# A change to a kernel

A Trainium2 kernel in raw Bass. Each change is traced through the code before it is run; then its result is given, and at the end why.

## The inputs

From the reference program:

~~~python
D_MODEL = 1024
BATCH = 1
SEQ = 512
DEPTH = 2
CTX_LEN = 256
GRID_W = 64
HEAD_DIM = 64
D_MIX = D_MODEL
GROUP_W = D_MIX // 4
Q_BLOCK = 128
ROPE_THETA = 10000.0
NORM_EPS = 1e-6
D_FF = 2816
MLA_HEADS = 4
MLA_Q_RANK = 256
MLA_KV_RANK = 128
MLA_NOPE = 64
MLA_ROPE = 32
MLA_V = 64
RWKV_HEADS = 4
RWKV_N = 64
RWKV_W_LORA = 32
RWKV_A_LORA = 32
RWKV_G_LORA = 64
RWKV_LNX_EPS = 64e-5
NA_HEADS = 4
NA_WIN_R = 8
NA_WIN_C = 16
GQA_Q_HEADS = 4
GQA_KV_HEADS = 2
MLA_COLS = MLA_Q_RANK + MLA_KV_RANK + MLA_ROPE
RWKV_COLS = 3 * GROUP_W + 2 * RWKV_W_LORA + 2 * RWKV_A_LORA + RWKV_G_LORA
NA_COLS = 3 * GROUP_W
GQA_COLS = (GQA_Q_HEADS + 2 * GQA_KV_HEADS) * HEAD_DIM
N_IN_COLS = MLA_COLS + RWKV_COLS + NA_COLS + GQA_COLS
MIX_SPLITS = [MLA_COLS, MLA_COLS + RWKV_COLS, MLA_COLS + RWKV_COLS + NA_COLS]
kernel_name = 'hybrid_parallel_group_diffusion_trunk'
~~~

## The kernel

This version passes the check below. Parts that the changes do not touch are left out, as marked.

~~~python
from contextlib import ExitStack
import numpy as np
import concourse.bass as bass
from concourse import mybir
F32 = mybir.dt.float32
F32R = mybir.dt.float32r
ACT = mybir.ActivationFunctionType
ALU = mybir.AluOpType
AXX = mybir.AxisListType.X
P = 128
D_MODEL, SEQ, CTX, DEPTH, D_FF = 1024, 512, 256, 2, 2816
GRID_W, HEAD = 64, 64
KD = D_MODEL // P
NT = SEQ + CTX
# ... lines 15 to 18 left out
NFH = NF // 2
NTT = NT // P
LT_TILES = SEQ // P
N_MOD = 9 * KD
# ... lines 23 to 26 left out
G_DECAY = float(np.exp(-0.5))
# ... lines 28 to 30 left out
COLS = {}
# ... lines 32 to 35 left out
    COLS[_name] = (_n, _n + _w)
    _n += _w
NCOL = _n
CONSTS = ["ident", "ones", "ones64", "rot_g", "rot_m", "sel_kr", "ident2"]
class Signal:
    def __init__(self, sem, first=0):
        self.sem, self.base = sem, first
    def at(self, n):
        return self.base + n
    def phase_end(self, n):
        self.base += n
def build_trunk(nc, A):
    with ExitStack() as ctx:
# ... lines 49 to 53 left out
        R_T = R_W + 6 * NFH * P * 4
        arena_size = nc.sbuf_usable_end - start
        ctx.enter_context(nc.sbuf_tensor("arena", [P, (arena_size - 64) // 4], F32))
        place = {"T": R_T}
        def at(name, shape, off, dt=F32):
            return nc.alloc_sbuf_tensor_at(name, shape, dt, offset=off)
        def tmp(name, shape, dt=F32):
            n = 4 * int(np.prod(shape[1:]))
            t = at(name, shape, place["T"], dt)
            place["T"] += (n + 31) // 32 * 32
            assert place["T"] <= start + arena_size, (name, place["T"])
            return t
        TOK = NT * 4
# ... lines 67 to 80 left out
        K_ = {n: const[:, i, :] for i, n in enumerate(CONSTS)}
        cols_all = tmp("cols", [P, DEPTH, NCOL])
        mod_all = tmp("mod", [P, DEPTH, 2, N_MOD])
        cols, mod = [cols_all[:, i, :] for i in range(DEPTH)], [mod_all[:, i, :, :] for i in range(DEPTH)]
        moda = tmp("moda", [P, 2, KD])
        small = tmp("small", [P, 16])
        c_raw = tmp("c_raw", [P, KD * 2])
        cond = tmp("cond", [P, 3, KD * 2])
        keep = tmp("keep", [P, KD])
        T0 = place["T"]
        rstd = tmp("rstd", [P, NTX])
        out_sb = [tmp(f"out_sb{i}", [P, NTX]) for i in range(2)]
        gate, glu = out_sb
# ... lines 94 to 102 stand in the diff
        ps = ctx.enter_context(nc.psum_tensor("ps", [P, 8, 512], F32))
        psf = ps[:, :, :].rearrange("p a b -> p (a b)")
        ps_slot = [psf[:, 0:NT], psf[:, 1024:1024 + NT]]
        HALF = SEQ // 2 + 2
# ... lines 107 to 114 left out
        def sem(name, first=0):
            return Signal(ctx.enter_context(nc.semaphore(name)), first)
        raw_loaded = [sem(f"raw_loaded{s}") for s in range(2)]
        hi_ready = [sem(f"w_hi_ready{s}") for s in range(2)]
        lo_ready = [sem(f"w_lo_ready{s}", 1) for s in range(2)]
        block_done = [sem(f"block_done{s}", 1) for s in range(2)]
        evacuated = [sem(f"psum_evacuated{s}", 1) for s in range(2)]
# ... lines 122 to 129 stand in the diff
        sum_ready = sem("sum_of_squares_ready")
        sq_summed, h_squared = sem("h_sq_summed"), sem("h_squared")
        ms_ready, rstd_ready, ln_done = sem("ms_ready"), sem("rstd_ready"), sem("ln_done")
        hn_hi_ready, hn_lo_ready = sem("hn_hi_ready"), sem("hn_lo_ready")
        moda_ready = sem("moda_ready")
        gate_scaled, up_scaled = sem("gate_scaled", 1), sem("up_scaled", 1)
# ... lines 136 to 138 left out
        shifted = [sem(f"out_shifted{s}", 1) for s in range(2)]
        stored = sem("out_stored")
        EPS, LN_Q64, LN_Q96, EPS_KK, EPS_LNX, FOLD, LN_HALF = 0, 1, 2, 3, 4, 5, 7
# ... lines 142 to 148 left out
        def load_block(sp, s, src, kt, use):
            sp.wait_ge(lo_ready[s].sem, lo_ready[s].at(use))
            sp.dma_start(raw[s][:, 0:kt * P], src).then_inc(raw_loaded[s].sem, 16)
# ... lines 152 to 154 left out
        def split_hi(act, s, kt, use):
            act.wait_ge(raw_loaded[s].sem, 16 * use + raw_loaded[s].at(16))
            act.wait_ge(block_done[s].sem, block_done[s].at(use))
            act.activation(w_hi[s][:, 0:kt, :].rearrange("p k n -> p (k n)"), raw[s][:, 0:kt * P],
                           ACT.Copy).then_inc(hi_ready[s].sem, 1)
        def split_lo(dve, s, kt, use):
            dve.wait_ge(hi_ready[s].sem, hi_ready[s].at(use + 1))
            dve.tensor_tensor(w_lo[s][:, 0:kt, :].rearrange("p k n -> p (k n)"), raw[s][:, 0:kt * P],
                              w_hi[s][:, 0:kt, :].rearrange("p k n -> p (k n)").bitcast(F32),
                              ALU.subtract).then_inc(lo_ready[s].sem, 1)
# ... lines 165 to 169 left out
        def product(pe, s, kt, out, mov_hi, mov_lo, nt, tile_ready=None, spans=None, before=0):
            spans = spans or ([(0, 512, 0), (512, NT, 512)] if nt == NT else [(0, 512, 0)])
            for k in range(kt):
                if tile_ready is not None:
                    pe.wait_ge(tile_ready.sem, tile_ready.at(before + k + 1))
# ... lines 175 to 179 left out
            mm.then_inc(block_done[s].sem, 1)
        def stripe_products(pe, out, moving, done):
            for k in range(KD):
                c = 32 * (k % STRIPES)
# ... lines 184 to 202 stand in the diff
                dve.tensor_tensor(mod[l][:, w, j0:j1],
                                  ps[:, bank, 2 * j0:2 * j1].rearrange("p (j w) -> p w j", w=2)[:, w, :],
                                  cols[l][:, a + j0:a + j1], ALU.add).then_inc(mod_ready.sem, 1)
            n += 2
            dve.wait_ge(mod_ready.sem, mod_ready.at(n))
            return n
        FIRST_GROUP = 4
        FIRST_LOADS = ((0, 4), (4, 8), (8, MOD_FIRST))
        def setup():
            n_setup = [0]
            with nc.Block() as block:
                @block.sync
                def _(sp):
                    sp.dma_start(c_raw[:, :], A["cT"]).then_inc(setup_loaded.sem, 16)
# ... lines 217 to 231 stand in the diff
                        pool.tensor_tensor(h_sq[:, :], h[:, k, :], h[:, k, :], ALU.mult).then_inc(h_squared.sem, 1)
                        pool.wait_ge(h_squared.sem, k)
                        pool.wait_ge(sq_summed.sem, k)
                        pool.tensor_tensor(sum_sq[:, 0:NT], sum_sq[:, 0:NT], h_sq[:, :], ALU.add).then_inc(sq_summed.sem, 1)
# ... lines 236 to 238 left out
                def _(act):
                    act.dma_start(h[:, :, :], A["xT"]).then_inc(setup_loaded.sem, 16)
                    act.dma_start(const[:, :, :], A["consts"]).then_inc(setup_loaded.sem, 16)
# ... lines 242 to 247 stand in the diff
                    dve.wait_ge(cond_step.sem, 1)
                    dve.scalar_tensor_tensor(out=cond[:, 1, :], in0=cond[:, 0, :], scalar=1.0, in1=c_raw[:, :],
                                             op0=ALU.add, op1=ALU.mult).then_inc(cond_ready.sem, 1)
                    dve.wait_ge(cond_ready.sem, 1)
                    dve.tensor_scalar(cond[:, 2, :], cond[:, 1, :], 0.5, None, ALU.mult).then_inc(cond_ready.sem, 1)
                    for g in range(MOD_FIRST // FIRST_GROUP):
                        dve.wait_ge(mod_first_ready.sem, g + 1)
                        dve.tensor_copy(mod_row_first[:, g * 512:(g + 1) * 512], ps[:, g, :]).then_inc(mod_copied.sem, 1)
                    dve.wait_ge(mod_turned.sem, MOD_FIRST // FIRST_GROUP)
                    n_setup[0] = mod_finish(dve, 0, 5, 0, MOD_FIRST, 0)
# ... lines 258 to 266 stand in the diff
                                            mod_first_ready)
                    for j in range(MOD_FIRST):
                        if j % FIRST_GROUP == 0:
                            pe.wait_ge(mod_copied.sem, j // FIRST_GROUP + 1)
                        mm = pe.matmul(ps[:, 5, 2 * j:2 * j + 2], mod_row_first[:, j * P:(j + 1) * P],
                                       small[:, FOLD:FOLD + 2], start=True, stop=True)
                        if j % FIRST_GROUP == FIRST_GROUP - 1:
                            mm.then_inc(mod_turned.sem, 1)
            setup_loaded.phase_end(80)
            mod_zeroed.phase_end(1)
            mod_copied.phase_end(MOD_FIRST // FIRST_GROUP)
            mod_turned.phase_end(MOD_FIRST // FIRST_GROUP)
# ... lines 279 to 286 stand in the diff
            a, b = COLS[gain]
            for w in range(2):
                dve.scalar_tensor_tensor(out=moda[:, w, :], in0=mod[l][:, w, (part + 1) * KD:(part + 2) * KD],
                                         scalar=1.0, in1=cols[l][:, a:b], op0=ALU.add,
# ... lines 291 to 294 left out
        def shifts_hi(act, l, part, nt, o=0):
            act.wait_ge(moda_ready.sem, moda_ready.at(2 * o + 2))
            act.activation(hn_hi[:, :, nt:nt + 2], shifts_of(l, part), ACT.Copy).then_inc(hn_hi_ready.sem, 1)
        def shifts_lo(dve, l, part, nt, o=0):
# ... lines 299 to 304 left out
        def gained_hi(act, tile, nt):
            for span, w in tokens_of(nt):
                mm = act.activation(hn_hi[:, bass.ds(tile, 1), span].rearrange("p a t -> p (a t)"),
                                    h[:, bass.ds(tile, 1), span].rearrange("p a t -> p (a t)"), ACT.Identity,
                                    scale=moda[:, w, bass.ds(tile, 1)])
# ... lines 310 to 319 left out
        def rstd_act(act, nt, half):
            act.wait_ge(ms_ready.sem, ms_ready.at(1))
            act.activation(lnv[:, 0:nt].rearrange("p (a t) -> p a t", a=2), sum_view(nt), ACT.Ln,
                           bias=small[:, EPS:EPS + 1], scale=1.0 / D_MODEL).then_inc(ln_done.sem, 1)
            act.wait_ge(ln_done.sem, ln_done.at(1))
            act.activation(rstd[:, 0:nt], lnv[:, 0:nt], ACT.Exp, scale=-0.5,
                           bias=small[:, LN_HALF:LN_HALF + 1] if half else 0.0).then_inc(rstd_ready.sem, 1)
        def sums_pe(pe, nt):
            pe.wait_ge(sum_ready.sem, sum_ready.at(3))
# ... lines 329 to 332 left out
        def sums_dve(dve, nt, half):
            dve.memset(rstd[:, nt:nt + 2 if nt == NT else nt + 4], 0.5 if half else 1.0).then_inc(sum_ready.sem, 1)
            dve.tensor_tensor(h_sq[:, 0:nt], h[:, KD - 1, 0:nt], h[:, KD - 1, 0:nt], ALU.mult).then_inc(sum_ready.sem, 1)
            dve.wait_ge(sum_ready.sem, sum_ready.at(2))
            dve.tensor_tensor(sum_sq[:, 0:nt], sum_sq[:, 0:nt], h_sq[:, 0:nt], ALU.add).then_inc(sum_ready.sem, 1)
        def gained_hi_after(act, s, tile, nt, n):
            act.wait_ge(evacuated[s].sem, n)
            gained_hi(act, tile, nt)
        def square_residual(pool, s, tile, n, summed, first=False):
            pool.wait_ge(evacuated[s].sem, n)
# ... lines 343 to 349 left out
            pool.tensor_tensor(sum_sq[:, 0:NT], sum_sq[:, 0:NT], h_sq[:, :], ALU.add).then_inc(sq_summed.sem, 1)
# ... lines 351 to 364 left out
        def add_residual(dve, s, tile, nt, part, n):
            dve.wait_ge(block_done[s].sem, n)
            for _, span, w in TWO:
# ... lines 368 to 370 left out
                mm = dve.scalar_tensor_tensor(out=hv, in0=ps_slot[s][:, span],
                                              scalar=mod_all[:, layer[0], w, bass.ds(part * KD + tile, 1)],
                                              in1=hv, op0=ALU.mult, op1=ALU.add)
            mm.then_inc(evacuated[s].sem, 1)
        def ffn(l, which, nt, following, mod_plan=None, more=True, fresh=False, nxt=None):
# ... lines 376 to 405 stand in the diff
                            step(i)
                        def load_down(i):
# ... lines 408 to 415 stand in the diff
                @block.gpsimd
                def _(pool):
                    if more:
                        square_residuals(pool, KD // 2)
                @block.scalar
                def _(act):
# ... lines 422 to 430 left out
                    def gate_up(i, half, last):
# ... lines 432 to 434 left out
                        act.wait_ge(gate_scaled.sem, i + gate_scaled.at(half * NFH + 1))
# ... lines 436 to 443 left out
                        act.activation(g_hi[:, bass.ds(i, 1), 0:nt].rearrange("p a t -> p (a t)"), glu[:, 0:nt],
                                       ACT.Copy).then_inc(g_hi_ready.sem, 1)
# ... lines 446 to 455 left out
                    for half in range(2):
# ... lines 457 to 459 left out
                        if half == 1 and nxt:
                            shifts_hi(act, nxt[0], nxt[2], nxt[3], 1)
                        with act.Fori(0, KD // 2 - 1) as i:
                            down(i, half, False)
# ... lines 464 to 471 stand in the diff
                        split_lo(dve, 0, KD, 0)
                        for k in range(KD - 1):
                            gained_lo(dve, k, nt, hn_hi_ready.at(k + 2))
                    sums_dve(dve, nt, True)
                    gained_lo(dve, KD - 1, nt, hn_hi_ready.at(KD + 1))
                    split_lo(dve, 1, KD, 0)
                    dve.wait_ge(rstd_ready.sem, rstd_ready.at(1))
# ... lines 479 to 485 stand in the diff
                        split_lo(dve, 0, nk, i + (b0 + 1))
# ... lines 487 to 492 stand in the diff
                        split_lo(dve, 1, nk, i + (b0 + 1))
                        dve.wait_ge(silu_ready.sem, i + silu_ready.at(half * NFH + 1))
                        dve.wait_ge(up_scaled.sem, i + up_scaled.at(half * NFH + 1))
                        for span, w in tokens_of(nt):
                            mm = dve.scalar_tensor_tensor(out=glu[:, span], in0=glu[:, span],
                                                          scalar=glu[:, nt + w:nt + w + 1], in1=tanh_g[:, span],
                                                          op0=ALU.add, op1=ALU.mult)
                        mm.then_inc(glu_ready.sem, 1)
                        dve.wait_ge(g_hi_ready.sem, i + g_hi_ready.at(half * NFH + 1))
# ... lines 502 to 509 stand in the diff
                            if not last:
                                split_lo(dve, s, NFH, i + (done + 1))
                            elif half == 0:
                                split_lo(dve, s, KD, PER_HALF)
                            elif s == 0 and following:
                                split_lo(dve, 0, KD, 2 * PER_HALF)
                            add_residual(dve, s, i * 2 + s, nt, part + 2, i + block_done[s].at(done + 1))
                            if half == 1 and nxt and not (last and s == 1):
                                gained_lo(dve, i * 2 + s, nxt[3], i * 2 + hn_hi_ready.at(KD + 1 + s + 2))
                    for half in range(2):
# ... lines 520 to 540 stand in the diff
                        pe.wait_ge(gate_scaled.sem, i + gate_scaled.at(half * NFH))
                        if is_first:
                            pe.wait_ge(evacuated[0].sem, evacuated[0].at(half * KD // 2))
                        product(pe, 0, KD, psf[:, 0:1024], hn_hi, hn_lo, nt, hn_lo_ready if first else None, slot_spans(nt), 1)
                        if first:
                            sums_pe(pe, nt)
                        pe.wait_ge(lo_ready[1].sem, i + lo_ready[1].at(b0 + 1))
                        pe.wait_ge(up_scaled.sem, i + up_scaled.at(half * NFH))
# ... lines 549 to 572 stand in the diff
                                pe.wait_ge(evacuated[s].sem, i + evacuated[s].at(half * KD // 2))
                                if first:
                                    pe.wait_ge((gate_scaled, up_scaled)[s].sem, (gate_scaled, up_scaled)[s].at((half + 1) * NFH))
                                product(pe, s, NFH, ps_slot[s], g_hi, g_lo, nt, g_lo_ready if first and s == 0 else None,
                                        before=half * NFH)
# ... lines 578 to 581 left out
            stream_end(2 * PER_HALF)
            for x in (gate_scaled, up_scaled, tanh_ready, silu_ready, glu_ready, g_hi_ready, g_lo_ready):
                x.phase_end(NF)
            for s in range(2):
# ... lines 586 to 606 stand in the diff
                    gained_hi(act, KD - 1, NT)
                    split_hi(act, 1, KD, 0)
                    rstd_act(act, NT, False)
                    def shift(i, s, dst):
                        act.wait_ge(evacuated[s].sem, i + evacuated[s].at(1))
# ... lines 612 to 614 left out
                        mm.then_inc(shifted[s].sem, 1)
# ... lines 616 to 622 left out
                def _(dve):
                    sums_dve(dve, NT, False)
                    gained_lo(dve, KD - 1, NT, hn_hi_ready.at(KD + 1))
                    split_lo(dve, 1, KD, 0)
                    dve.wait_ge(rstd_ready.sem, rstd_ready.at(1))
                    def scale(i, s):
                        dve.wait_ge(block_done[s].sem, i + block_done[s].at(1))
# ... lines 630 to 641 stand in the diff
                        for s in range(2):
                            pe.wait_ge(lo_ready[s].sem, i + lo_ready[s].at(1))
                            pe.wait_ge(evacuated[s].sem, i + evacuated[s].at(0))
                            product(pe, s, KD, psf[:, s * 1024:(s + 1) * 1024], hn_hi, hn_lo, NT,
# ... lines 646 to 650 left out
                        pair(i)
            norm_end()
            stream_end(pairs)
# ... lines 654 to 662 stand in the diff
                    with sp.Fori(1, pairs) as i:
                        for s in range(2):
                            load_block(sp, s, A["wout"][l, i * 2 + s], KD, i)
# ... lines 666 to 670 left out
                def _(act):
                    split_hi(act, 0, KD, 0)
                    for k in range(KD):
                        act.activation(g_hi[:, k, 0:nt], mix[:, k, 0:nt], ACT.Copy).then_inc(mix_hi_ready.sem, 1)
                        if k == 1:
# ... lines 676 to 681 stand in the diff
                            gained_hi_after(act, s, i * 2 + s, nxt[3], i + evacuated[s].at(1))
                    split_hi(act, 0, KD, pairs)
                    gained_hi_after(act, 0, KD - 2, nxt[3], evacuated[0].at(pairs))
                @block.vector
                def _(dve):
# ... lines 687 to 695 left out
                    def step(i, last):
                        for s in range(2):
                            if not last or s == 0:
                                split_lo(dve, s, KD, i + 1)
                            add_residual(dve, s, i * 2 + s, nt, 5, i + block_done[s].at(1))
                            if not (last and s == 1):
                                gained_lo(dve, i * 2 + s, nxt[3], i * 2 + hn_hi_ready.at(s + 2))
# ... lines 703 to 706 left out
                def _(pe):
                    def pair(i, first=False):
                        for s in range(2):
                            pe.wait_ge(lo_ready[s].sem, i + lo_ready[s].at(1))
# ... lines 711 to 716 stand in the diff
            stream_end(pairs)
# ... lines 718 to 723 stand in the diff
        rope = tmp("rope", [P, 4, SEQ])
        bias = tmp("bias", [P, 4, 14 * GRID_W])
        w_mla = tmp("w_mla", [P, 3 * 4 * MLA_D + 256])
# ... lines 727 to 744 left out
        def head_norms():
# ... lines 746 to 756 left out
            first = len(out)
# ... lines 758 to 762 left out
        def qkv(l):
            units, first = head_norms()
# ... lines 765 to 772 left out
            with nc.Block() as block:
# ... lines 774 to 780 left out
                def _(act):
# ... lines 782 to 789 left out
                    def rstd_of(n):
# ... lines 791 to 794 left out
                        act.activation(hln[rows, :], ps_slot[n % 2][rows, :], ACT.Ln, bias=small[rows, EPS:EPS + 1],
                                       scale=inv).then_inc(hln_done.sem, 1)
# ... lines 797 to 799 left out
                        act.activation(hrstd[rows, n % 2, :], hln[rows, :], ACT.Exp, scale=-0.5,
                                       bias=0.0 if lnc is None else small[rows, lnc:lnc + 1]).then_inc(hrstd_ready.sem, 1)
                    for gi, g in enumerate(groups):
# ... lines 803 to 807 left out
                        if gi == 0:
                            for m in range(N_PROJ):
                                act.wait_ge(proj_ready.sem, proj_ready.at(m + 1))
                                ps_proj = ps_projs[m % 2]
                                if m < 8:
                                    dst = (q_mla[m] if m < 4 else k_mla[m - 4])[0:MLA_D, :]
                                    act.activation(dst, ps_proj[0:MLA_D, :], ACT.Copy).then_inc(proj_copied.sem, 1)
                                else:
                                    act.activation(v_mla[:, 3 * (m - 8):3 * (m - 7), :].rearrange("p a b -> p (a b)"),
                                                   ps_proj, ACT.Copy).then_inc(proj_copied.sem, 1)
# ... lines 818 to 940 left out
        scores_ready, biased, max_ready, exp_ready = sem("scores_ready"), sem("scores_biased"), sem("max_ready"), sem("exp_ready")
# ... lines 942 to 948 left out
        def attention(l, nt):
# ... lines 950 to 977 left out
            with nc.Block() as block:
# ... lines 979 to 1026 left out
                def _(act):
                    for n in range(N + 3):
                        if n < N:
# ... lines 1030 to 1033 left out
                            act.activation(probs[:, n % 2, k0:NT], ps_s[n % 2][:, k0:NT], ACT.Exp,
                                           bias=stats[:, n % 4:n % 4 + 1],
                                           accum_out=stats[:, 4 + n % 4:5 + n % 4]).then_inc(exp_ready.sem, 1)
# ... lines 1037 to 1051 left out
                def _(pool):
                    pool.wait_ge(keep_ready.sem, keep_ready.at(2))
                    own = 0
                    for n in range(SHIFTED):
                        t = u[:, U_RW + n, :]
                        wide = lambda c: c.broadcast_to([P, NT])
# ... lines 1058 to 1155 left out
        def rwkv(l, nt, following):
# ... lines 1157 to 1159 left out
            slots = [psf[:, i * 1024:i * 1024 + NT] for i in range(4)]
# ... lines 1161 to 1211 left out
            with nc.Block() as block:
# ... lines 1213 to 1220 left out
                def _(act):
# ... lines 1222 to 1239 left out
                    def decays(r):
                        hp, d = ROUNDS[r]
                        before, through, rest = (f[4], f[3], f[5]) if d == 0 else (f[5], f[6], f[4])
# ... lines 1243 to 1251 left out
                        act.activation(chunk_decay[:, r % 2, :], f[3][:, CH - 1::CH], ACT.Exp,
                                       scale=-G_DECAY).then_inc(exps_out.sem, 1)
# ... lines 1254 to 1294 left out
                    for hp in range(2):
# ... lines 1296 to 1298 left out
                        link(act.activation(f[2][:, :], slots[1], ACT.Ln, bias=small[:, EPS_LNX:EPS_LNX + 1],
                                            scale=1.0 / HEAD))
# ... lines 1301 to 1452 left out
                def _(dve):
# ... lines 1454 to 1477 left out
                    for r, (hp, d) in enumerate(ROUNDS):
# ... lines 1479 to 1488 left out
                        for g in range(GROUPS):
# ... lines 1490 to 1495 left out
                            dve.tensor_tensor(x_inv[:, gs, :], x_inv[:, gs, :], eye, ALU.add).then_inc(x_ready.sem, 1)
# ... lines 1497 to 1522 left out
                        dve.tensor_tensor(trans[:, :, :].rearrange("p (t b) c -> p t b c", b=2), by_chunk(2),
                                          trans[:, :, :].rearrange("p (t b) c -> p t b c", b=2),
                                          ALU.add).then_inc(trans_ready.sem, 1)
                        dve.wait_ge(chunk_ready.sem, chunk_ready.at(2 * r + 2))
                        dve.tensor_tensor(r_eff[:, :], slots[3], ar[:, 1 + r % 2, :], ALU.add).then_inc(reff_ready.sem, 1)
                        dve.wait_ge(sadd_copied.sem, sadd_copied.at(r + 1))
                        for i, c in enumerate(ORDER[d][:-1]):
                            dve.wait_ge(state_mm.sem, state_mm.at(r * (NCH - 1) + i + 1))
                            dve.tensor_tensor(state[:, (i + 1) % 2, :], ps[:, 2 + i % 2, 0:CH], s_add[:, c, :],
                                              ALU.add).then_inc(state_ready.sem, 1)
                        dve.wait_ge(y_ready.sem, y_ready.at(r + 1))
                        dve.wait_ge(yloc_copied.sem, yloc_copied.at(r + 1))
                        if d == 0:
                            dve.tensor_tensor(y_sum[hp][:, :], slots[0], y_loc[:, :], ALU.add).then_inc(round_done.sem, 1)
                        else:
                            link(dve.tensor_tensor(y_loc[:, :], slots[0], y_loc[:, :], ALU.add))
                            dve.tensor_tensor(y_sum[hp][:, :], y_sum[hp][:, :], y_loc[:, :],
                                              ALU.add).then_inc(round_done.sem, 1)
                        dve.wait_ge(round_done.sem, round_done.at(r + 1))
                    for hp in range(2):
# ... lines 1543 to 1545 left out
                        dve.scalar_tensor_tensor(out=f[0][:, :], in0=slots[0], scalar=-1.0 / HEAD, in1=y_sum[hp][:, :],
                                                 op0=ALU.mult, op1=ALU.add).then_inc(fin_v.sem, 1)
# ... lines 1548 to 1556 left out
                        dve.tensor_tensor(mix[:, 2 + hp, :], f[0][:, :], slots[3], ALU.mult).then_inc(fin_v.sem, 1)
# ... lines 1558 to 1585 left out
                    sp.wait_ge(stored.sem, 16)
        setup()
        for l in range(DEPTH):
            last = l == DEPTH - 1
# ... lines 1590 to 1606 stand in the diff
    w = w.reshape(w.shape[:-2] + (r // P, P, c // P, P))
    n = w.ndim
    return np.ascontiguousarray(np.moveaxis(w, [n - 2, n - 3, n - 4, n - 1], [n - 4, n - 3, n - 2, n - 1]))
def blocks(w):
    t = tiles_of(w)
    return t.reshape(t.shape[:-2] + (-1,))
def layout(x, c, ctx, c_ctx, w_mod, b_mod, norm_ffn1, ffn1_w_gu, ffn1_w_down, norm_mix, w_in, w_out,
# ... lines 1614 to 1617 left out
    L = DEPTH
    f = np.float32
    def colsof(v):
        return v.reshape(L, -1, P).transpose(0, 2, 1)
    A = {}
# ... lines 1623 to 1629 stand in the diff
        gus.append(np.stack([g, up], 2).reshape(L, 2 * NF, P, D_MODEL))
    A["wgu"] = np.stack(gus, 1)
    A["wdn"] = np.stack([blocks(w.reshape(L, 2, NFH * P, D_MODEL)) for w in (ffn1_w_down, ffn2_w_down)], 1)
# ... lines 1633 to 1670 left out
def constants():
# ... lines 1672 to 1674 left out
    def rot(widths, offset=0):
        R = np.zeros((P, P))
        at = offset
        for w in widths:
            hf = w // 2
# ... lines 1680 to 1690 left out
    A = {"consts": np.ascontiguousarray(np.stack([mats[n] for n in CONSTS], 1))}
    small = np.zeros((P, 16), f)
    small[:, 0:5] = np.array([1e-6, np.log(HEAD ** -0.5), np.log(MLA_D ** -0.5), 1e-12, 64e-5])
    small[[0, 32, 64, 96], 5] = 1
    small[[1, 33, 65, 97], 6] = 1
# ... lines 1696 to 1699 left out
    def table(axes):
        c, s = [], []
        for axis, w in axes:
            hf = w // 2
# ... lines 1704 to 1719 left out
    for d in range(2):
        before = (i[:, None] < i[None, :]) if d == 0 else (i[:, None] > i[None, :])
# ... lines 1722 to 1736 left out
    A = {n: nc.dram_tensor(n, a.shape, mybir.dt.from_np(a.dtype), kind="ExternalInput").ap()
         for n, a in arrays.items()}
# ... lines 1739 to 1743 left out
~~~

## The check

Each version is built for the chip and then run in the instruction-level simulator with its race detector on. The run must end, and the outputs must be finite and agree with the reference within bounds. A version can fail by a data race, a semaphore race, a deadlock, NaN or inf, wrong values, a read of memory that it has not written, or a refusal by the build. The simulator fills memory that was never written with NaN and refuses most reads of bytes that still belong to an earlier tile. The race detector takes semaphore waits and drains, with what follows from them, as order. Queue order serves between TensorE's matmuls and transposes, except in the row-tile case below; on another engine it does not order a compute instruction's write after an earlier compute instruction's read, whatever the distance. It also counts as data races, when nothing orders them, two engines on one PSUM bank and 32-partition quadrant, reads included; two matmuls from different row tiles of one tiling mode into one bank and quadrant; and two Pool instructions in which different Q7 cores both read or both write the same 16 partitions, the cores being counted from each operand's start partition. A wait on an engine's compute instruction covers its earlier compute instructions. Most reads of SBUF or PSUM bytes last written under another tensor's name are refused, padding included.

## Change 1, to the kernel above

~~~diff
--- before.py
+++ after.py
@@ -94,9 +94,9 @@
         tanh_g = tmp("tanh_g", [P, NT])
         sum_sq = out_sb[1]
         h_sq = tmp("h_sq", [P, NT])
-        MOD_SLOTS = 3
-        mod_row = tmp("mod_row", [P, MOD_SLOTS * P])
-        w_mod = tmp("w_mod", [P, MOD_SLOTS, D_MODEL])
+        w_mod_two = at("w_mod_two", [P, D_MODEL], place["T"] - 2 * TOK)
+        w_mod = [tmp("w_mod_one", [P, D_MODEL]), w_mod_two]
+        cond_rows = tmp("cond_rows", [P, 2, D_MODEL])
         MOD_FIRST = 16
         w_mod_first = at("w_mod_first", [P, MOD_FIRST, D_MODEL], R_N)
         mod_row_first = at("mod_row_first", [P, MOD_FIRST * P], R_T - MOD_FIRST * P * 4)
@@ -122,8 +122,10 @@
         setup_loaded = sem("setup_loaded")
         cond_step, cond_ready = sem("cond_step"), sem("cond_ready")
         mod_ready = sem("mod_ready")
-        mod_loaded = [sem(f"w_mod_loaded{i}") for i in range(MOD_SLOTS)]
-        mod_used = sem("w_mod_used", 1)
+        mod_first_loaded = [sem(f"w_mod_first_loaded{i}") for i in range(3)]
+        mod_loaded = [sem(f"w_mod_loaded{i}") for i in range(2)]
+        mod_used = [sem(f"w_mod_used{i}", 1) for i in range(2)]
+        cond_spread, cond_copied = sem("cond_spread"), sem("cond_copied")
         mod_zeroed = sem("mod_psum_zeroed")
         mod_first_ready = sem("mod_first_rows_ready")
         mod_copied, mod_turned = sem("mod_rows_copied"), sem("mod_rows_turned")
@@ -184,19 +186,49 @@
                 mm = pe.matmul(out[c:c + 2, :], cond[:, 2, 2 * k:2 * k + 2], moving(k), start=(k < STRIPES),
                                stop=(k >= KD - STRIPES))
             mm.then_inc(done.sem, 1)
-        def mod_rows(pe, slots, use):
-            for m in range(slots):
-                pe.wait_ge(mod_loaded[m].sem, use(m) * 16 + mod_loaded[m].at(16))
-            stripe_products(pe, ps[:, 4, 0:slots * P], lambda k: w_mod[:, 0:slots, k * P:(k + 1) * P], mod_used)
-        def mod_turn(pe, slots, bank, column, copied):
-            pe.wait_ge(mod_copied.sem, copied)
-            for m in range(slots):
-                mm = pe.matmul(ps[:, bank, bass.ds((column + m) * 2, 2)], mod_row[:, m * P:(m + 1) * P],
-                               small[:, FOLD:FOLD + 2], start=True, stop=True)
-            mm.then_inc(mod_turned.sem, 1)
-        def mod_copy(dve, slots, ready):
-            dve.wait_ge(mod_used.sem, ready)
-            dve.tensor_copy(mod_row[:, 0:slots * P], ps[:, 4, 0:slots * P]).then_inc(mod_copied.sem, 1)
+        def spread_cond(pe, banks):
+            for w, bank in enumerate(banks):
+                if w == 1 and banks[0] == banks[1]:
+                    pe.wait_ge(cond_copied.sem, cond_copied.at(1))
+                for k in range(KD):
+                    mm = pe.matmul(psf[:, bank * 512 + k * P:bank * 512 + (k + 1) * P],
+                                   cond[:, 2, 2 * k + w:2 * k + w + 1].broadcast_to([P, P]), K_["ident"],
+                                   start=True, stop=True)
+                mm.then_inc(cond_spread.sem, 1)
+        def copy_cond(act, banks):
+            for w, bank in enumerate(banks):
+                act.wait_ge(cond_spread.sem, cond_spread.at(w + 1))
+                act.activation(cond_rows[:, w, :], psf[:, bank * 512:bank * 512 + D_MODEL],
+                               ACT.Copy).then_inc(cond_copied.sem, 1)
+        def spread_end():
+            cond_spread.phase_end(2)
+            cond_copied.phase_end(2)
+        def mod_load(sp, l, buf, j, done):
+            sp.wait_ge(mod_used[buf].sem, mod_used[buf].at(done))
+            sp.dma_start(w_mod[buf][:, :], A["wmod"][l, j]).then_inc(mod_loaded[buf].sem, 16)
+        def mod_slot(dve, l, buf, j, before, wide, last_buf, last_uses):
+            dve.wait_ge(mod_loaded[buf].sem, before * 16 + mod_loaded[buf].at(16))
+            dve.wait_ge(mod_used[last_buf].sem, last_uses + mod_used[last_buf].at(0))
+            for w in range(wide):
+                products = w_mod[buf][:, :].rearrange("p (a b) -> p a b", a=2)
+                mm = dve.scalar_tensor_tensor(out=products if w == wide - 1 else ps[:, 4:7:2, :], in0=products, scalar=1.0,
+                                              in1=cond_rows[:, w, :].rearrange("p (a b) -> p a b", a=2),
+                                              op0=ALU.mult, op1=ALU.mult,
+                                              accum_out=mod_all[:, l, w, bass.ds(j, 1)])
+            mm.then_inc(mod_used[buf].sem, 1)
+        def mod_biased(dve, l, j0, j1, uses, wide=2):
+            for buf, n in enumerate(uses):
+                if n:
+                    dve.wait_ge(mod_used[buf].sem, mod_used[buf].at(n))
+            a = COLS["bmod"][0]
+            for w in range(wide):
+                mm = dve.tensor_tensor(mod[l][:, w, j0:j1], mod[l][:, w, j0:j1], cols[l][:, a + j0:a + j1], ALU.add)
+            mm.then_inc(mod_ready.sem, 1)
+        def mod_end(uses, biased):
+            for buf, n in enumerate(uses):
+                mod_loaded[buf].phase_end(16 * n)
+                mod_used[buf].phase_end(n)
+            mod_ready.phase_end(biased)
         def mod_finish(dve, l, bank, j0, j1, n):
             a = COLS["bmod"][0]
             for w in range(2):
@@ -217,15 +249,14 @@
                     sp.dma_start(cols_all[:, :, :], A["cols"]).then_inc(setup_loaded.sem, 16)
                     for i, (a, b) in enumerate(FIRST_LOADS):
                         sp.dma_start(w_mod_first[:, a:b, :],
-                                     A["wmod"][0, a:b].rearrange("j p n -> p j n")).then_inc(mod_loaded[i].sem, 16)
+                                     A["wmod_first"][a:b].rearrange("j p n -> p j n")).then_inc(mod_first_loaded[i].sem, 16)
                     for s in range(2):
                         sp.dma_start(raw[s][:, 0:KD * P], A["wgu"][0, 0, s]).then_inc(raw_loaded[s].sem, 16)
                     sp.wait_ge(setup_loaded.sem, 80)
                 @block.gpsimd
                 def _(pool):
-                    for x in lo_ready + block_done + evacuated + shifted + [gate_scaled, up_scaled]:
+                    for x in lo_ready + block_done + evacuated + shifted + [gate_scaled, up_scaled] + mod_used:
                         pool.sem_inc(x.sem, 1)
-                    pool.sem_inc(mod_used.sem, 1)
                     pool.wait_ge(setup_loaded.sem, 80)
                     pool.tensor_tensor(sum_sq[:, 0:NT], h[:, 0, :], h[:, 0, :], ALU.mult).then_inc(sq_summed.sem, 1)
                     for k in range(1, KD - 1):
@@ -242,6 +273,7 @@
                     act.dma_start(small[:, :], A["small"]).then_inc(setup_loaded.sem, 16)
                     act.wait_ge(setup_loaded.sem, 80)
                     act.activation(cond[:, 0, :], c_raw[:, :], ACT.Tanh, scale=0.5).then_inc(cond_step.sem, 1)
+                    copy_cond(act, (6, 6))
                 @block.vector
                 def _(dve):
                     dve.memset(ps[:, 0:MOD_FIRST // FIRST_GROUP, :], 0.0).then_inc(mod_zeroed.sem, 1)
@@ -258,9 +290,11 @@
                 @block.tensor
                 def _(pe):
                     pe.wait_ge(cond_ready.sem, 2)
+                    pe.wait_ge(setup_loaded.sem, 80)
+                    spread_cond(pe, (6, 6))
                     pe.wait_ge(mod_zeroed.sem, 1)
                     for i, (a, b) in enumerate(FIRST_LOADS):
-                        pe.wait_ge(mod_loaded[i].sem, 16)
+                        pe.wait_ge(mod_first_loaded[i].sem, 16)
                         for j in range(a, b, FIRST_GROUP):
                             stripe_products(pe, ps[:, j // FIRST_GROUP, :],
                                             lambda k: w_mod_first[:, j:j + FIRST_GROUP, k * P:(k + 1) * P],
@@ -279,8 +313,7 @@
             mod_ready.phase_end(n_setup[0])
             h_squared.phase_end(KD - 2)
             sq_summed.phase_end(KD - 1)
-            for i in range(MOD_SLOTS):
-                mod_loaded[i].phase_end(16)
+            spread_end()
         def tokens_of(nt):
             return [(span, w) for _, span, w in TWO if span.start < nt]
         def norm_gains(dve, l, gain, part, o=0):
@@ -376,30 +409,20 @@
             part = 0 if which == 0 else 6
             gain = "n1" if which == 0 else "n2"
             PER_HALF = NFH + KD // 2
-            ml, mj0, steps, extra = mod_plan or (0, 0, (0, 0), (0, 0))
-            mod_from = [mj0, mj0 + NFH * steps[0] + extra[0]]
-            mod_upto = [mod_from[1], mod_from[1] + NFH * steps[1] + extra[1]]
-            turns = [0]
-            for hf in range(2):
-                turns.append(turns[-1] + (NFH if steps[hf] else 0) + (1 if extra[hf] else 0))
-            n_mod = [0]
-            uses = [[0] * MOD_SLOTS]
-            for hf in range(2):
-                uses.append([n + NFH * (i < steps[hf]) + (i < extra[hf]) for i, n in enumerate(uses[-1])])
-            def mod_load(sp, slot, column, done):
-                sp.wait_ge(mod_used.sem, done)
-                sp.dma_start(w_mod[:, slot, :], A["wmod"][ml, column]).then_inc(mod_loaded[slot].sem, 16)
+            MODS = (NFH + 2, NFH)
+            ml, mj0 = mod_plan or (0, 0)
+            mod_from = (mj0, mj0 + MODS[0])
             with nc.Block() as block:
                 @block.sync
                 def _(sp):
                     for half in range(2):
                         b0 = half * PER_HALF
-                        r, j0 = steps[half], mod_from[half]
+                        j0 = mod_from[half]
                         def step(i, loads=True):
                             for s in range(2 if loads else 0):
                                 load_block(sp, s, A["wgu"][l, which, i * 2 + (half * NF + s)], KD, i + b0)
-                            for s in range(r):
-                                mod_load(sp, s, i * r + (j0 + s), i + mod_used.at(turns[half]))
+                            if mod_plan:
+                                mod_load(sp, ml, 0, i + j0, i + half * MODS[0])
                         if half == 0:
                             step(0, loads=False)
                         with sp.Fori(1 if half == 0 else 0, NFH) as i:
@@ -408,8 +431,9 @@
                             for s in range(2):
                                 load_block(sp, s, A["wdn"][l, which, half, i * 2 + s], NFH, i + (b0 + NFH))
                         load_down(0)
-                        for s in range(extra[half]):
-                            mod_load(sp, s, j0 + NFH * r + s, mod_used.at(turns[half + 1] - 1))
+                        if mod_plan and half == 0:
+                            for n in range(NFH, MODS[0]):
+                                mod_load(sp, ml, 0, j0 + n, n)
                         with sp.Fori(1, KD // 2) as i:
                             load_down(i)
                     next_loads(sp, following, KD, 2 * PER_HALF)
@@ -464,8 +488,6 @@
                         down(KD // 2 - 1, half, True)
                 @block.vector
                 def _(dve):
-                    if mod_plan:
-                        dve.memset(ps[:, 4, :], 0.0).then_inc(mod_zeroed.sem, 1)
                     if fresh:
                         norm_gains(dve, l, gain, part)
                         shifts_lo(dve, l, part, nt)
@@ -479,7 +501,6 @@
                     def gate_up(i, half, last):
                         b0 = half * PER_HALF
                         nk = NFH if last else KD
-                        r = steps[half]
                         dve.wait_ge(block_done[0].sem, i + block_done[0].at(b0 + 1))
                         dve.tensor_tensor(slot_like(gate, nt), slot_all(0, nt), slot_like(rstd, nt),
                                           ALU.mult).then_inc(gate_scaled.sem, 1)
@@ -487,6 +508,8 @@
                         dve.wait_ge(tanh_ready.sem, i + tanh_ready.at(half * NFH + 1))
                         dve.scalar_tensor_tensor(out=tanh_g[:, 0:nt], in0=tanh_g[:, 0:nt], scalar=1.0, in1=gate[:, 0:nt],
                                                  op0=ALU.add, op1=ALU.mult).then_inc(silu_ready.sem, 1)
+                        if mod_plan:
+                            mod_slot(dve, ml, 0, i + mod_from[half], i + half * MODS[0], 2, 0, i + half * MODS[0])
                         dve.wait_ge(block_done[1].sem, i + block_done[1].at(b0 + 1))
                         dve.tensor_tensor(slot_like(glu, nt), slot_all(1, nt), slot_like(rstd, nt),
                                           ALU.mult).then_inc(up_scaled.sem, 1)
@@ -502,8 +525,6 @@
                         dve.tensor_tensor(g_lo[:, bass.ds(i, 1), 0:nt].rearrange("p a t -> p (a t)"), glu[:, 0:nt],
                                           g_hi[:, bass.ds(i, 1), 0:nt].rearrange("p a t -> p (a t)").bitcast(F32),
                                           ALU.subtract).then_inc(g_lo_ready.sem, 1)
-                        if r:
-                            mod_copy(dve, r, i + mod_used.at(turns[half] + 1))
                     def down(i, half, last):
                         done = half * PER_HALF + NFH
                         for s in range(2):
@@ -520,21 +541,19 @@
                         with dve.Fori(0, NFH - 1) as i:
                             gate_up(i, half, False)
                         gate_up(NFH - 1, half, True)
+                        if mod_plan:
+                            for n in range(NFH, MODS[half]):
+                                mod_slot(dve, ml, 0, mod_from[half] + n, n, 2, 0, n)
+                            mod_biased(dve, ml, mod_from[half], mod_from[half] + MODS[half], (sum(MODS[0:half + 1]),))
+                            dve.wait_ge(mod_ready.sem, mod_ready.at(half + 1))
                         if half == 1 and nxt:
                             norm_gains(dve, *nxt[0:3], 1)
                             shifts_lo(dve, nxt[0], nxt[2], nxt[3], 1)
-                        if mod_upto[half] > mod_from[half]:
-                            if extra[half]:
-                                mod_copy(dve, extra[half], mod_used.at(turns[half + 1]))
-                            dve.wait_ge(mod_turned.sem, mod_turned.at(turns[half + 1]))
-                            n_mod[0] = mod_finish(dve, ml, 6 + half, mod_from[half], mod_upto[half], n_mod[0])
                         with dve.Fori(0, KD // 2 - 1) as i:
                             down(i, half, False)
                         down(KD // 2 - 1, half, True)
                 @block.tensor
                 def _(pe):
-                    if mod_plan:
-                        pe.wait_ge(mod_zeroed.sem, mod_zeroed.at(1))
                     def gate_up(i, half, first=False, is_first=False):
                         b0 = half * PER_HALF
                         pe.wait_ge(lo_ready[0].sem, i + lo_ready[0].at(b0 + 1))
@@ -549,24 +568,11 @@
                         if is_first:
                             pe.wait_ge(evacuated[1].sem, evacuated[1].at(half * KD // 2))
                         product(pe, 1, KD, psf[:, 1024:2048], hn_hi, hn_lo, nt, spans=slot_spans(nt))
-                        r = steps[half]
-                        if r:
-                            if not is_first:
-                                mod_turn(pe, r, 6 + half, i * r + (mod_from[half] - r),
-                                         i + mod_copied.at(turns[half]))
-                            mod_rows(pe, r, lambda m: i + uses[half][m])
                     for half in range(2):
                         b0 = half * PER_HALF
                         gate_up(0, half, first=(half == 0), is_first=True)
                         with pe.Fori(1, NFH) as i:
                             gate_up(i, half)
-                        if steps[half]:
-                            mod_turn(pe, steps[half], 6 + half, mod_from[half] + (NFH - 1) * steps[half],
-                                     mod_copied.at(turns[half] + NFH))
-                        if extra[half]:
-                            mod_rows(pe, extra[half], lambda m: uses[half][m] + NFH * (m < steps[half]))
-                            mod_turn(pe, extra[half], 6 + half, mod_from[half] + NFH * steps[half],
-                                     mod_copied.at(turns[half + 1]))
                         def down(i, first):
                             for s in range(2):
                                 pe.wait_ge(lo_ready[s].sem, i + lo_ready[s].at(b0 + NFH + 1))
@@ -586,21 +592,35 @@
                 evacuated[s].phase_end(KD)
             if more:
                 squares_end()
-            mod_used.phase_end(turns[2])
-            mod_zeroed.phase_end(1 if mod_plan else 0)
-            mod_copied.phase_end(turns[2])
-            mod_turned.phase_end(turns[2])
-            mod_ready.phase_end(n_mod[0])
-            for i in range(MOD_SLOTS):
-                mod_loaded[i].phase_end(16 * uses[-1][i])
-        def in_proj(l):
+            if mod_plan:
+                mod_end((sum(MODS),), 2)
+        def in_proj(l, mj0, wide):
             pairs = N_IN // 2
+            mods = N_MOD - mj0
+            rounds, tail = min(mods // 3, pairs - 1), mods - 3 * min(mods // 3, pairs - 1)
+            uses = (2 * rounds + (tail > 0), rounds + (tail > 1))
             with nc.Block() as block:
                 @block.sync
                 def _(sp):
-                    with sp.Fori(1, pairs) as i:
+                    def loads(i, s):
+                        load_block(sp, s, A["win"][l, i * 2 + s], KD, i)
+                    mod_load(sp, l, 0, mj0, 0)
+                    sp.wait_ge(sum_ready.sem, sum_ready.at(3))
+                    def step(i, following):
+                        loads(i + 1, 0)
+                        mod_load(sp, l, 1, i * 3 + (mj0 + 1), i)
+                        loads(i + 1, 1)
+                        mod_load(sp, l, 0, i * 3 + (mj0 + 2), i * 2 + 1)
+                        if following:
+                            mod_load(sp, l, 0, i * 3 + (mj0 + 3), i * 2 + 2)
+                    with sp.Fori(0, rounds - 1) as i:
+                        step(i, True)
+                    step(rounds - 1, tail > 0)
+                    if tail > 1:
+                        mod_load(sp, l, 1, N_MOD - 1, rounds)
+                    for i in range(rounds + 1, pairs):
                         for s in range(2):
-                            load_block(sp, s, A["win"][l, i * 2 + s], KD, i)
+                            loads(i, s)
                 @block.scalar
                 def _(act):
                     act.preload_act_table_set("natural_log_exp_and_others")
@@ -630,12 +650,23 @@
                         dve.wait_ge(shifted[s].sem, i + shifted[s].at(0))
                         dve.tensor_tensor(slot_like(out_sb[s], NT), slot_all(s, NT), slot_like(rstd, NT),
                                           ALU.mult).then_inc(evacuated[s].sem, 1)
-                    with dve.Fori(0, pairs - 1) as i:
+                    with dve.Fori(0, rounds) as i:
+                        scale(i, 0)
+                        split_lo(dve, 0, KD, i + 1)
+                        mod_slot(dve, l, 0, i * 3 + mj0, i * 2, wide, 0, i * 2)
+                        mod_slot(dve, l, 1, i * 3 + (mj0 + 1), i, wide, 0, i * 2 + 1)
+                        scale(i, 1)
+                        split_lo(dve, 1, KD, i + 1)
+                        mod_slot(dve, l, 0, i * 3 + (mj0 + 2), i * 2 + 1, wide, 1, i + 1)
+                    for i in range(rounds, pairs - 1):
                         for s in range(2):
                             scale(i, s)
                             split_lo(dve, s, KD, i + 1)
-                    for s in range(2):
-                        scale(pairs - 1, s)
+                    scale(pairs - 1, 0)
+                    for n in range(tail):
+                        mod_slot(dve, l, n, mj0 + 3 * rounds + n, (2 - n) * rounds, wide, 0, 2 * rounds + n)
+                    mod_biased(dve, l, mj0, N_MOD, uses, wide)
+                    scale(pairs - 1, 1)
                 @block.tensor
                 def _(pe):
                     def pair(i, first=False):
@@ -654,9 +685,11 @@
             for s in range(2):
                 evacuated[s].phase_end(pairs)
                 shifted[s].phase_end(pairs)
+            mod_end((uses[0], uses[1]), 1)
         mix_hi_ready, mix_lo_ready = sem("mix_hi_ready"), sem("mix_lo_ready")
-        def out_proj(l, nt, following, nxt):
+        def out_proj(l, nt, following, nxt, spread):
             pairs = KD // 2
+            COND_BANKS = (4, 6)
             with nc.Block() as block:
                 @block.sync
                 def _(sp):
@@ -676,6 +709,8 @@
                             split_hi(act, 1, KD, 0)
                     act.wait_ge(mix_lo_ready.sem, mix_lo_ready.at(KD))
                     shifts_hi(act, nxt[0], nxt[2], nxt[3])
+                    if spread:
+                        copy_cond(act, COND_BANKS)
                     with act.Fori(0, pairs - 1) as i:
                         for s in range(2):
                             split_hi(act, s, KD, i + 1)
@@ -711,6 +746,8 @@
                             pe.wait_ge(evacuated[s].sem, i + evacuated[s].at(0))
                             product(pe, s, KD, ps_slot[s], g_hi, g_lo, nt,
                                     mix_lo_ready if first and s == 0 else None)
+                    if spread:
+                        spread_cond(pe, COND_BANKS)
                     pair(0, first=True)
                     with pe.Fori(1, pairs) as i:
                         pair(i)
@@ -718,6 +755,8 @@
             for s in range(2):
                 evacuated[s].phase_end(pairs)
             squares_end()
+            if spread:
+                spread_end()
             mix_hi_ready.phase_end(KD)
             mix_lo_ready.phase_end(KD)
         place["T"] = T0
@@ -1590,17 +1629,17 @@
             layer[0] = l
             first = l == 0
             nt = SEQ if last else NT
-            ffn(l, 0, NT, [A["win"][l, s] for s in range(2)], (0, MOD_FIRST, (3, 2), (1, 0)) if first else None, fresh=first,
+            ffn(l, 0, NT, [A["win"][l, s] for s in range(2)], (0, MOD_FIRST) if first else (l, 3 * KD), fresh=first,
                 nxt=(l, "nm", 3, NT))
-            in_proj(l)
+            in_proj(l, (5 if first else 6) * KD, 2 if first else 1)
             qkv(l)
             attention(l, nt)
             rwkv(l, nt, [A["wout"][l, s] for s in range(2)])
-            out_proj(l, nt, [A["wgu"][l, 1, s] for s in range(2)], (l, "n2", 6, nt))
+            out_proj(l, nt, [A["wgu"][l, 1, s] for s in range(2)], (l, "n2", 6, nt), first)
             if last:
                 ffn(l, 1, nt, [], more=False)
             else:
-                ffn(l, 1, nt, [A["wgu"][l + 1, 0, s] for s in range(2)], (l + 1, 0, (3, 3), (3, 3)), nxt=(l + 1, "n1", 0, NT))
+                ffn(l, 1, nt, [A["wgu"][l + 1, 0, s] for s in range(2)], (l + 1, 0), nxt=(l + 1, "n1", 0, NT))
         store()
 def tiles_of(w, rows=P):
     r, c = w.shape[-2:]
@@ -1623,7 +1662,8 @@
     xt = np.concatenate([x[0], ctx[0]], 0)
     A["xT"] = np.ascontiguousarray(xt.T.reshape(KD, P, NT).transpose(1, 0, 2))
     A["cT"] = np.ascontiguousarray(np.stack([c[0], c_ctx], 1).reshape(KD, P, 2).transpose(1, 0, 2)).reshape(P, 2 * KD)
-    A["wmod"] = blocks(w_mod)
+    A["wmod_first"] = blocks(w_mod[0, :, 0:16 * P])
+    A["wmod"] = np.ascontiguousarray(w_mod.transpose(0, 2, 1)).reshape(L, N_MOD, P, D_MODEL)
     gus = []
     for w in (ffn1_w_gu, ffn2_w_gu):
         g, up = blocks(w[:, :, :D_FF]), blocks(w[:, :, D_FF:])
~~~

### Trace

1. Hunks in order.
- Buffers: `mod_row` and the three-slot `w_mod` go; `w_mod_one`, `w_mod_two` (laid over earlier tiles) and `cond_rows` come.
- Semaphores: `mod_first_loaded` x3, `mod_loaded` x2, `mod_used` x2 (first=1), `cond_spread`, `cond_copied`.
- Helpers: `mod_rows/mod_turn/mod_copy` become `spread_cond`, `copy_cond`, `mod_load`, `mod_slot`, `mod_biased`, `mod_end`.
- setup: first loads come from `wmod_first`; Pool increments both `mod_used`; spreading uses banks 6 and 7.
- ffn: 13 + 11 modulation columns on DVE through buffer 0; the PE and memset parts go.
- in_proj: the remaining columns, both buffers, `wide` 2 or 1.
- out_proj: spreading into banks 4-7 when `spread`.
- Call sites and host layout: column starts 16, 24, 40, 48 and 0; `wmod` transposed.

2. Placement. `w_mod_two` starts at `place["T"] - 2 * TOK`. TOK = 768*4 = 3072, and the last two tiles are `tanh_g` and `h_sq`, so its 4096 bytes cover `tanh_g` and 1024 bytes of `h_sq`. Could a load overwrite a live `h_sq`? Only in_proj loads buffer 1, after `sp.wait_ge(sum_ready.sem, sum_ready.at(3))`, and the third increment is the DVE sum that reads `h_sq`. The printed in_proj DVE and PE code makes no later use of either tile. Later writers such as `h_sq[:, 0:nt]` rewrite what they read. That closes it.

3. Space. Removed: 3*128*4 = 1536 and 3*4096 = 12288, together 13824 bytes. Added: 4096 + 8192 = 12288. The total shrinks by 1536 bytes, so it fits.

4. Spreading in setup. PE now waits `cond_ready` 2 and `setup_loaded` 80, so `cond` and `ident` are written. With the stationary operand broadcast over 128 columns, each output row holds the 128 values of `cond`, which is the wanted row. The Trainium skill gives `lhsT.T @ rhs`, and each matmul writes 128 columns inside one bank. For w = 0, PE increments `cond_spread` to 1; ACT copies banks 6-7 and raises `cond_copied` to 1; PE waits for that before w = 1. No cycle arises. DVE meanwhile clears banks 0-3 and the turn uses bank 5.

5. Spreading in out_proj uses banks 4-5 and then 6-7, so the ACT read of the first pair does not meet the PE write of the second. The products after it use banks 0-3. `cond_rows` lies past `T0`, so the mixer phases may clobber it; layer 0 rewrites it here before ffn(0,1). It then serves ffn(1,0) and in_proj(1). No fault here.

6. ffn counts. NFH = 11 and MODS = (13, 11). Half 0 loads columns 16..26 at done 0..10, then 27 and 28 at done 11 and 12. The DVE slots wait `before*16 + 16` with before = 0..12. Half 1 has done = 13..23 and columns 29..39. The middle trip i = 5 of half 0 waits for load value 96 and use count 5. `mod_end((24,), 2)` moves the bases by 384, 24 and 2, which agree. The down loads start after buffer waits that DVE satisfies in order, with no cycle: column 28 waits use 12, produced after `gate_up` and independent of the remaining down loads.

7. in_proj counts, layer 0: 72 - 40 = 32 columns. N_IN is not printed in full, but the constants give 416 + 960 + 768 + 512 = 2656 columns, and padding can add more. With rounds r, buffer 0 receives 2r + (tail > 0) loads and buffer 1 r + (tail > 1). In trip i the slots use before = 2i, i, 2i + 1, matching the sync sequence. The tail uses (2 - n)*r, which is 2r and r. These agree for a tail up to 2; a larger one would depend on the hidden N_IN.

8. Inside `mod_slot` with `wide` = 2. Do its two DVE instructions conflict? For w = 0 the output is `ps[:, 4:7:2, :]` and the input is `products`, that is, `w_mod[buf]`. For w = 1 the expression `out=products if w == wide - 1` selects `w_mod[buf]` as output. So the second instruction writes the 4096 bytes per partition that the first reads.

9. Is there an order between them? The waits on `mod_loaded[buf]` and `mod_used[last_buf]` both stand before the `for w` loop. Only `mm` of the last w carries `then_inc(mod_used[buf].sem, 1)`; the w = 0 instruction increments nothing, and no wait or drain stands between the two. The check says that queue order on an engine other than TensorE does not order a write after an earlier read, at any distance. The engine is VectorE. This is an unordered write after read, first met in ffn(0,0), i = 0, buffer 0, column 16.

10. A test of that finding: setup's Pool loop writes `h_sq` for k = 2 after the sum that reads it for k = 1, with a wait on `sq_summed` between, and that version passes. This does not lower certainty about how strictly the detector applies the rule, and the rule as stated covers step 9 without exception.

11. Remaining `mod_slot` accesses. The PSUM junk writes of consecutive slots are ordered by the wait on `mod_used[last_buf]`. The in-place second instruction reads and writes one pattern; the Trainium skill names no 2-port mode for a two-input operation. The next DMA into the buffer waits `mod_used`.

12. Layer 1. `in_proj(l, (5 if first else 6) * KD, 2 if first else 1)` gives columns 48..71 with wide = 1, so `mod_all[:, 1, 1, 48:72]` is written neither by `mod_slot` nor by `mod_biased`. Who reads it? `shifts_hi` in out_proj waits two `moda_ready` increments, and `norm_gains` runs `for w in range(2)` over `(part + 1) * KD`, with part = 6: columns 56..63 of w = 1. `hn_hi[:, :, nt:nt + 2]` also takes two shift columns. `mod_all` has no memset in the printed code and lies before `T0`. So never-written bytes, filled with NaN, are read.

13. Could that stay harmless? With nt = 512, `tokens_of` uses w = 0 only, so the extra column need not reach the output, but the NaN still arises on the way. It is a second fault, late in the run.

14. Ranking. The first fault met is the unordered read and overwrite of `w_mod[0]` by two DVE instructions in ffn(0,0); its absence of order holds on every schedule. The unwritten second modulation column follows in layer 1's out_proj, as a never-written read or NaN. The forecast is a failure by data race, with the unwritten read as the alternative if the detector lets the queue order stand.

Verdict before the run: it fails with a data race (chance of passing: 7 in 100).

### Result

The version read memory that it had not written, or went out of bounds.

~~~text
RuntimeError: Attempt to read data for sbuf tensor mod_66 (id: 24) accessed memory that's uninitialized
~~~

## Trying a fix

Step 12 found this fault. The message names `mod_66`, the tile behind `mod_all`: layer 1 calls `in_proj` with `wide` 1, so row 1 of columns 48 to 71 stays unwritten while `norm_gains` and the shifts read it. Clearing it in setup keeps the narrow row; the number 24 is the tensor id.

~~~diff
--- before.py
+++ after.py
@@ -277,4 +277,5 @@
                 @block.vector
                 def _(dve):
+                    dve.memset(mod_all[:, DEPTH - 1, 1, 6 * KD:9 * KD], 0.0)
                     dve.memset(ps[:, 0:MOD_FIRST // FIRST_GROUP, :], 0.0).then_inc(mod_zeroed.sem, 1)
                     dve.wait_ge(cond_step.sem, 1)
~~~

The memset writes exactly the 24 columns that layer 1 leaves out, and later waits on DVE instructions cover it, so no count or space total changes. With 512 tokens only row 0 is applied, so zeros stay harmless. The main risk is the fault of step 9, the in-place overwrite after an unordered DVE read. The run got past layer 0 if the detector reports at once, which favours a pass without proving it. Chance of passing: 70 in 100.

The patched version passed the check.

The run confirms that writing row 1 of the 24 columns ends the refused read; the patched version was not run on a chip. This cures the unwritten read, but with zeros in place of modulation values, and it keeps the narrow row. `in_proj` with `wide` 2 in both layers is another place to mend. Of that row, `norm_gains` with part 6 reads columns 56 to 63; its call in `out_proj` stands in left-out lines, and the shifts' reads rest on the left-out `shifts_of`. "Only row 0 is applied" likewise rests on the left-out `TWO`.

## Why change 1 failed

The deciding rule is the check's refusal of a read of memory that the version has not written. Before the change, `mod_finish` looped over both w, so every column it finished had both rows. On a chip the result would likely survive (not run): with nt = 512, `tokens_of` appears to yield w = 0 only, and each moving column of a product stays in its own output column.

The trace in hindsight. Step 12 had the cause; step 14 ranked it below step 9's "unordered write after read". Step 9 applied the stated rule to the two DVE instructions in `mod_slot` without exception. Step 10 found no contrary evidence: Pool rewrites `h_sq` for k = 2 only after a wait on `sq_summed` that follows the sum that read it for k = 1, in a kernel that passes. An omission certain on every schedule should still have stood above the suspicion.

The patched version keeps the w = 0 and w = 1 pair unchanged, still without a wait, and passes, so the pair was not reported; steps 9 and 14 were wrong to make it the fault that fails the check. Why the detector does not report it is not printed, and the pass settles nothing about a chip.

Step 13 spoke of NaN arising; the simulator refused the read itself, so no NaN had to travel. Step 7 worked out layer 0 only; layer 1 has 24 columns, hence 8 rounds and tail 0 if `pairs` is at least 9, with no fault in the counts.

To carry over. When a change narrows what is computed for the last layer, list every reader of the full width and check that each narrowed too, or that what it still reads is written elsewhere. Rank a certain unwritten read above an ordering suspicion.
